# A change to a kernel

A Trainium2 kernel in Tile. Each change is traced through the code before it is run; then its result is given, and at the end why.

## The inputs

From the reference program:

~~~python
D_MODEL = 1024
BATCH = 1
SEQ = 1024
DEPTH = 1
N_META = 16
BLOCK = 128
MLA_HEADS = 8
QK_NOPE = 64
QK_ROPE = 32
V_HEAD = 64
Q_LORA = 256
KV_LORA = 128
ROPE_THETA = 10000.0
MLA_WIDTH = MLA_HEADS * V_HEAD
CONV_CH = 512
CONV_K = 31
CONV_WIDTH = CONV_CH
MIX_WIDTH = MLA_WIDTH + CONV_WIDTH
IN_COLS = 2 * CONV_CH + Q_LORA + KV_LORA + QK_ROPE
N_KEYS = 128
N_EXPERTS = N_KEYS * N_KEYS
PEER_HEADS = 8
PEER_DK = 128
PEER_DK_HALF = PEER_DK // 2
PEER_TOPK = 16
PEER_CHUNK = 128
NORM_EPS = 1e-6
kernel_name = "hymba_conformer_mla_peer_block"
_drawn_inputs = setup_inputs
def setup_inputs(seed: int = 0) -> dict:
    key = jax.random.key(seed)
    ks = jax.random.split(key, 24)
    f32 = jnp.float32
    L, D = DEPTH, D_MODEL
    def nrm(k, shape, scale):
        return jax.random.normal(k, shape, f32) * scale
    def gain(k, shape):
        return 1.0 + 0.02 * jax.random.normal(k, shape, f32)
    return {
        "x": jax.random.normal(ks[0], (BATCH, SEQ, D), f32),
        "meta": nrm(ks[1], (N_META, D), 1.0),
        "g_mix_norm": gain(ks[2], (L, D)),
        "w_in": nrm(ks[3], (L, D, IN_COLS), D ** -0.5),
        "g_q": gain(ks[4], (L, Q_LORA)),
        "w_uq": nrm(ks[5], (L, Q_LORA, MLA_HEADS * (QK_NOPE + QK_ROPE)), Q_LORA ** -0.5),
        "g_kv": gain(ks[6], (L, KV_LORA)),
        "w_ukv": nrm(ks[7], (L, KV_LORA, MLA_HEADS * (QK_NOPE + V_HEAD)), KV_LORA ** -0.5),
        "conv_w": nrm(ks[8], (L, CONV_K, CONV_CH), CONV_K ** -0.5),
        "conv_b": nrm(ks[9], (L, CONV_CH), 0.02),
        "g_conv_ln": gain(ks[10], (L, CONV_CH)),
        "b_conv_ln": nrm(ks[11], (L, CONV_CH), 0.02),
        "g_out_attn": gain(ks[12], (L, MLA_WIDTH)),
        "g_out_conv": gain(ks[13], (L, CONV_WIDTH)),
        "w_out": nrm(ks[14], (L, MIX_WIDTH, D), MIX_WIDTH ** -0.5),
        "g_ffn_norm": gain(ks[15], (L, D)),
        "peer_wq": nrm(ks[16], (L, D, PEER_HEADS * PEER_DK), D ** -0.5),
        "peer_keys": nrm(ks[17], (L, PEER_HEADS, 2, N_KEYS, PEER_DK_HALF), PEER_DK_HALF ** -0.5),
        "peer_u": nrm(ks[18], (L, N_EXPERTS, D), D ** -0.5),
        "peer_v": nrm(ks[19], (L, N_EXPERTS, D), (PEER_HEADS * PEER_TOPK) ** -0.5),
        "g_final": gain(ks[20], (D,)),
    }
def setup_inputs(seed=0):
    import zlib
    import numpy as np
    out = dict(_drawn_inputs(seed))
    spreads = {}
    factors = {'g_mix_norm': 2.895,
     'g_q': 5.579,
     'g_kv': 3.195,
     'conv_b': 2.904,
     'g_conv_ln': 13.796,
     'b_conv_ln': 14.235,
     'g_out_attn': 18.566,
     'g_out_conv': 18.527,
     'g_ffn_norm': 32.546,
     'g_final': 8.832}
    for name, (base, spread) in spreads.items():
        noise = np.random.default_rng([zlib.crc32(name.encode()), seed]).standard_normal(out[name].shape)
        drawn = base * np.exp(spread * noise) if base else spread * noise
        out[name] = __import__('jax').numpy.asarray(drawn.astype(out[name].dtype))
    for name, factor in factors.items():
        out[name] = (out[name] * factor).astype(out[name].dtype)
    return out
~~~

## The kernel

This version passes the check below. Parts that the changes do not touch are left out, as marked.

~~~python
import itertools
import math
from contextlib import ExitStack
from types import SimpleNamespace
import numpy as np
import concourse.bass as bass
import concourse.tile as tile
from concourse import mybir
from concourse._compat import with_exitstack
from concourse.masks import make_identity
F32 = mybir.dt.float32
F32R = mybir.dt.float32r
BF = mybir.dt.bfloat16
F16 = mybir.dt.float16
I32 = mybir.dt.int32
U32 = mybir.dt.uint32
AF = mybir.ActivationFunctionType
OP = mybir.AluOpType
AX = mybir.AxisListType
PSUM = bass.MemoryType.PSUM
DRAM = bass.MemoryType.DRAM
P = 128
D = 1024
KD = D // P
S = 1024
NM = 16
T = S + NM
NC = S // P
CH = 512
CK = 31
QL = 256
H = 8
DQ = 96
DN = 64
DR = 32
HF = DR // 2
DV = 64
LAT = 416
NK = 128
TK = 16
EPS = 1e-6
BIG = 3.0e38
BLOCKS = [(0, 1, 0, 8), (1, 1, 0, 4), (2, 2, 0, 2), (4, 4, 0, 1),
          (0, 1, 8, 8), (1, 1, 4, 4), (2, 1, 2, 3), (3, 1, 2, 2), (4, 1, 1, 2), (5, 3, 1, 1), (8, 8, 0, 1)]
NCAND = sum(na * nb for _, na, _, nb in BLOCKS)
NC1 = sum(na * nb for _, na, _, nb in BLOCKS[:4])
HB = 1
SC = [(0, 128), (128, 128), (256, 256), (512, 256), (768, 256)]
WMAX = max(n for _, n in SC)
NW = WMAX // P
TC = 260
SETS = [[-1, 0, 1], [2, 3, 4], [5, 6, 7]]
WT = 512
ORDER = "B1 C1 S1 B2 C2 T1 S2 B3 C3 T2 S3 B4 X0 C4 T3 E0 E1 Y0 S4 T4 E2 N0 E3 U3 G32 D0"
RATE = 1.1
CONV_POOL = [3]
GATHER = [0, 1, 2, 3]
DENSE = [4, 5, 6, 7]
ND = len(DENSE) * P
WRAW = 8
WRAW0 = 5
WS = 4
CSPLIT = 640
NG = 4
NPR = 5
TG = 32
TH = 8
GSCALE = 2.0 ** 14
STB = 3
ALP = [1, 3]
GEB = 3
UB = (4, 3)
XB = "c"
HACC = 1
RP = ['f', 'a', 'o']
PGT = "bs"
RSQRT_MAGIC = float(0x5F3759DF - 2 ** 22 - 2 ** 30)
@with_exitstack
def trunk_kernel(ctx, tc, x, meta, g_mix, w_ab, w_lat, g_q, w_uq, g_kv, w_ukv, conv_w, conv_b,
                 g_ln, b_ln, g_out, w_out, g_ffn, wq, keys, u_tab, v_tab, u_t, g_fin, cs, out):
    nc = tc.nc
    V, A, G, PE = nc.vector, nc.scalar, nc.gpsimd, nc.tensor
    RW = dict(reuse_waits="tile")
    const = ctx.enter_context(tc.tile_pool(name="const", bufs=1))
    dram = ctx.enter_context(tc.tile_pool(name="dram", bufs=1, space=DRAM))
    banks = {}
    def bank(name, shape=(P, 512), tag="c"):
        pool, n, t = banks[tag]
        return pool.tile(list(shape), F32, name=name, tag=t, bufs=n)
    def open_banks(pool, **tags):
        banks.update({t: (pool, n, t) for t, n in tags.items()})
    def bank_b(name, shape=(P, 512)):
        return bank(name, shape, "b")
    h_d = [dram.tile([P, D], F32, name=f"h_d{c}") for c in range(NC)]
    xn_d = [dram.tile([P, D], F32, name=f"xn_d{c}") for c in range(NC)]
    g_d = dram.tile([NK // NG, P, ND // TG, NG * TG], F32, name="g_d")
    q_d = [dram.tile([DQ, H, P], F32, name=f"q_d{c}") for c in range(NC)]
    k_d = [dram.tile([DQ, H, P], F32, name=f"k_d{c}") for c in range(NC)]
    v_d = [dram.tile([P, H, DV], F32, name=f"v_d{c}") for c in range(NC)]
    y_d = [dram.tile([P, CH], F32, name=f"y_d{c}") for c in range(NC)]
    km_d = dram.tile([DQ, H, NM], F32, name="km_d")
    vm_d = dram.tile([NM, H, DV], F32, name="vm_d")
    ident = const.tile([P, P], F32, name="ident")
    make_identity(nc, ident)
    ident_b = const.tile([P, P], BF, name="ident_b")
    V.tensor_copy(ident_b, ident)
    mask_b = const.tile([P, P], BF, name="mask_b")
    G.memset(mask_b, 0.0)
    G.affine_select(out=mask_b, in_=mask_b, pattern=[[-1, P]], compare_op=OP.is_ge, fill=-1e30,
                    base=0, channel_multiplier=1)
    iota_c = const.tile([P, NCAND, 8], F16, name="iota_c")
    G.iota(iota_c, pattern=[[1, NCAND], [0, 8]], base=0, channel_multiplier=0, allow_small_or_imprecise_dtypes=True)
    def load(pool, ap, shape, name):
        t = pool.tile(shape, F32, name=name)
        nc.sync.dma_start(t, ap)
        return t
    def load_bcast(t, ap):
        nc.sync.dma_start(t, bass.AP(tensor=ap.tensor, offset=ap.offset, ap=[[0, P], [1, t.shape[-1]]]))
        return t
    def rsqrt(ss, n, width, name):
        p = ss.shape[0]
        t = const.tile([P, 3, width], F32, name=name, tag=f"rs{width}", bufs=6)
        m, y, w = t[:p, 0], t[:p, 1], t[:p, 2]
        V.tensor_scalar(m, ss, -0.5 / n, -0.5 * EPS, op0=OP.mult, op1=OP.add)
        V.tensor_scalar(y.bitcast(I32), m.bitcast(I32), -0.5, RSQRT_MAGIC, op0=OP.mult, op1=OP.add)
        for _ in range(3):
            if width == 1:
                V.tensor_scalar(w, y, y, m, op0=OP.mult, op1=OP.mult)
            else:
                V.tensor_tensor(w, y, y, op=OP.mult)
                V.tensor_tensor(w, w, m, op=OP.mult)
            V.scalar_tensor_tensor(y, w, 1.5, y, op0=OP.add, op1=OP.mult)
        return y
    pow_c = const.tile([P, 2, 2], F32, name="pow_c")
    G.memset(pow_c[:, 0], EPS)
    G.memset(pow_c[:, 1], -0.5)
    def rsqrt_p(ms, name):
        p, w = ms.shape
        G.tensor_tensor(ms, ms, pow_c[:p, 0, :w], op=OP.add)
        G.tensor_tensor(ms, ms, pow_c[:p, 1, :w], op=OP.pow)
        return ms
    def sumsq(src, name, p=P, scale=1.0, pool=const):
        n = src.shape[-1]
        junk = pool.tile([P, D], BF, name=name + "j", tag="junk", bufs=1)
        ss = const.tile([P, 1], F32, name=name, tag="ss", bufs=8)
        A.activation(junk[:p, :n], src, AF.Square, accum_out=ss[:p], scale=scale)
        return ss[:p]
    def inv_rms(src, name):
        n = src.shape[-1]
        if name[0] in RP:
            return rsqrt_p(sumsq(src, name[0] + "s" + name[1:], P, n ** -0.5), name)
        return rsqrt(sumsq(src, name[0] + "s" + name[1:]), n, 1, name[0] + "r" + name[1:])
    def transpose_to(dst, src, m):
        PE.transpose(dst, src, ident[:m, :m])
    def split_w(pool, ap, shape, name, bufs, eng):
        nk, n = shape
        raw = pool.tile([P, WT], F32, name=name + "r", tag="wraw", bufs=4)
        hi = pool.tile([P, WT], F32R, name=name + "h", tag="whi", bufs=bufs)
        lo = pool.tile([P, WT], F32R, name=name + "l", tag="wlo", bufs=bufs)
        r, hh, ll = [t[:, :nk * n].rearrange("p (k n) -> p k n", n=n) for t in (raw, hi, lo)]
        nc.sync.dma_start(r, ap)
        A.activation(hh, r, AF.Copy)
        eng.tensor_tensor(ll, r, hh.bitcast(F32), op=OP.subtract)
        return hh, ll
    def load_w(pool, ap, shape, name):
        t = pool.tile([P, WT], F32, name=name, tag="wraw", bufs=dim.wraw)
        r = t.rearrange("p (k n) -> p k n", n=shape[1])[:, :shape[0]]
        nc.sync.dma_start(r, ap)
        return r
    def mm3(dst, lhs, rhs, first, last):
        for j, (l, r) in enumerate(((lhs[0], rhs[0]), (lhs[0], rhs[1]), (lhs[1], rhs[0]))):
            PE.matmul(dst, l, r, start=first and j == 0, stop=last and j == 2)
    def to_T(src, m, XT, c0, k0=0, nk=KD, bank=bank):
        for b in range(0, nk, 4):
            n = min(4, nk - b)
            tp = bank("tp")
            for j in range(n):
                transpose_to(tp[:, j * P:j * P + m], src[:m, (b + j) * P:(b + j + 1) * P], m)
            tv = tp.rearrange("p (k t) -> p k t", t=P)[:, :n, :m]
            if not isinstance(XT, (list, tuple)):
                A.activation(XT[:, k0 + b:k0 + b + n, c0:c0 + m], tv, AF.Copy)
                continue
            A.activation(XT[0][:, k0 + b:k0 + b + n, c0:c0 + m], tv, AF.Copy)
            V.tensor_tensor(XT[1][:, k0 + b:k0 + b + n, c0:c0 + m], tv,
                            XT[0][:, k0 + b:k0 + b + n, c0:c0 + m].bitcast(F32), op=OP.subtract)
    def col0(j):
        return 0 if j < 0 else NM + j * P
    def rows(j):
        return NM if j < 0 else P
    def phase_a():
        ax_ctx, aw_ctx = ExitStack(), ExitStack()
        ps_a = ExitStack()
        psa = ps_a.enter_context(tc.tile_pool(name="psa", bufs=1, space=PSUM, **RW))
        open_banks(psa, ac=2, ab=2, ap=3, aq=1)
        al = al_ctx.enter_context(tc.tile_pool(name="al", bufs=1, **RW))
        pj = al_ctx.enter_context(tc.tile_pool(name="pj", bufs=1, **RW))
        ax = ax_ctx.enter_context(tc.tile_pool(name="ax", bufs=1, **RW))
        aw = aw_ctx.enter_context(tc.tile_pool(name="aw", bufs=1, **RW))
        def r4(name):
            return al.tile([P, D], F32, name=name, tag="late", bufs=2)
        XT = [ax.tile([P, KD, T], F32R, name=f"hn{i}") for i in range(2)]
        gmix = load_bcast(aw.tile([P, D], F32, name="gmix"), g_mix)
        lats = {}
        def norm_in(j):
            m = rows(j)
            xt = r4(f"x{j}")
            nc.sync.dma_start(xt[:m], meta if j < 0 else x[j * P:(j + 1) * P])
            r = rsqrt_p(sumsq(xt[:m], f"xs{j}", m, D ** -0.5, al), f"xr{j}")
            V.scalar_tensor_tensor(xt[:m], xt[:m], r, gmix[:m], op0=OP.mult, op1=OP.mult)
            to_T(xt, m, XT, col0(j), bank=lambda n: bank(n, tag="ab"))
        def latent(si, js):
            pl = [bank(f"lat{j}", tag="ap") for j in js]
            for k in range(KD):
                w = split_w(aw, w_lat[:, k:k + 1], (1, LAT), f"wl{si}_{k}", WS, G)
                for i, j in enumerate(js):
                    c0, m = col0(j), rows(j)
                    mm3(pl[i][:m, :LAT], (XT[0][:, k, c0:c0 + m], XT[1][:, k, c0:c0 + m]),
                        (w[0][:, 0], w[1][:, 0]), k == 0, k == KD - 1)
            for i, j in enumerate(js):
                lats[j] = pj.tile([P, LAT], F32, name=f"l{j}", tag="lat", bufs=NC + 1)
                A.activation(lats[j][:rows(j)], pl[i][:rows(j), :LAT], AF.Copy)
        def project(j):
            m = rows(j)
            l = lats[j]
            ss = pj.tile([P, 2], F32, name=f"ls{j}", tag="ls", bufs=2)
            junk = al.tile([P, D], BF, name=f"lj{j}", tag="junk", bufs=1)
            A.activation(junk[:m, :QL], l[:m, :QL], AF.Square, accum_out=ss[:m, 0:1], scale=QL ** -0.5)
            A.activation(junk[:m, :P], l[:m, QL:QL + P], AF.Square, accum_out=ss[:m, 1:2], scale=P ** -0.5)
            r = rsqrt_p(ss[:m], f"lq{j}")
            V.tensor_scalar(l[:m, :QL], l[:m, :QL], r[:, 0:1], None, op0=OP.mult)
            V.tensor_scalar(l[:m, QL:QL + P], l[:m, QL:QL + P], r[:, 1:2], None, op0=OP.mult)
            tp = bank(f"lt{j}", tag="aq")
            for b in range(3):
                transpose_to(tp[:, b * P:b * P + m], l[:m, b * P:(b + 1) * P], m)
            lT = pj.tile([P, 3, P], F32, name=f"lT{j}", tag="lT", bufs=2)
            A.activation(lT[:, :, :m], tp.rearrange("p (k t) -> p k t", t=P)[:, :3, :m], AF.Copy)
            cst = pj.tile([P, DR], F32, name=f"cst{j}", tag="cst", bufs=2)
            nc.sync.dma_start(cst[:m], cs[col0(j):col0(j) + m])
            def rope(dst, src, nh):
                co = cst[:m, None, :HF].broadcast_to([m, nh, HF])
                sn = cst[:m, None, HF:].broadcast_to([m, nh, HF])
                t = pj.tile([P, 4, H, HF], F32, name="rt", tag="rt", bufs=1)
                x1, x2 = src[:, :, :HF], src[:, :, HF:]
                tt = [t[:m, q, :nh] for q in range(4)]
                V.tensor_tensor(tt[0], x1, co, op=OP.mult)
                V.tensor_tensor(tt[1], x2, sn, op=OP.mult)
                V.tensor_tensor(tt[2], x2, co, op=OP.mult)
                V.tensor_tensor(tt[3], x1, sn, op=OP.mult)
                V.tensor_tensor(dst[:, :, :HF], tt[0], tt[1], op=OP.subtract)
                V.tensor_tensor(dst[:, :, HF:], tt[2], tt[3], op=OP.add)
            def headsT(src, dst_d, name):
                ht = pj.tile([DQ, H, P], F32, name=name, tag="hT", bufs=2)
                for b in range(2):
                    tq = bank("tq", tag="ap")
                    for q in range(4):
                        transpose_to(tq[:DQ, q * P:q * P + m], src[:m, 4 * b + q], m)
                    A.activation(ht[:, 4 * b:4 * b + 4, :m], tq.rearrange("p (k t) -> p k t", t=P)[:DQ, :, :m], AF.Copy)
                nc.scalar.dma_start(dst_d, ht[:, :, :m])
            kf = pj.tile([P, H, DQ], F32, name=f"kf{j}", tag="qk", bufs=2)
            vt = pj.tile([P, H, DV], F32, name=f"vt{j}", tag="vt", bufs=1)
# ... lines 261 to 266 left out
            kr = pj.tile([P, 1, DR], F32, name=f"kr{j}", tag="kr", bufs=1)
# ... lines 268 to 271 left out
            if j >= 0:
                qf = pj.tile([P, H, DQ], F32, name=f"qf{j}", tag="qk", bufs=2)
# ... lines 274 to 280 left out
        def conv_v(b, c0, n, acc):
            for k in range(CK):
                hv = hist[b][:, NM + c0 + k:NM + c0 + k + n]
                if k == 0:
                    V.tensor_scalar(acc, hv, cw[:, b, 0:1], cb[:, b:b + 1], op0=OP.mult, op1=OP.add)
                else:
                    V.scalar_tensor_tensor(acc, hv, cw[:, b, k:k + 1], acc, op0=OP.mult, op1=OP.add)
        def conv_g(b, c0, n, acc, pool):
            acc2 = pool.tile([P, n], F32, name=f"odd{b}_{c0}", tag=f"odd{n}", bufs=1)
            for k in range(CK):
# ... lines 291 to 296 left out
                else:
                    tmp = pool.tile([P, n], F32, name=f"ct{b}_{k}", tag=f"ct{n}", bufs=2 if c0 else 4)
# ... lines 299 to 301 left out
        def conv_ln(j, accs):
# ... lines 303 to 305 left out
            st = al.tile([P, 8], F32, name=f"st{j}", tag="st", bufs=2)
# ... lines 307 to 327 left out
        A.activation(wukv, wukv, AF.Copy, scale=gkv[:, 0:1])
# ... lines 329 to 335 left out
        gln = load_bcast(al.tile([P, CH], F32, name="gln"), g_ln)
        bln = load_bcast(al.tile([P, CH], F32, name="bln"), b_ln)
        goc = load_bcast(al.tile([P, CH], F32, name="goc"), g_out[CH:])
        hist = [al.tile([P, 30 + T], F32, name=f"hist{b}") for b in range(4)]
# ... lines 340 to 342 left out
        for b in range(4):
            ws = [[split_w(aw, w_ab[4 * half + b, :, kk:kk + 4], (4, P), f"w{b}_{half}_{kk}", WS, G) for kk in (0, 4)]
                  for half in range(2)]
            for q in range(0, T, TC):
# ... lines 347 to 354 left out
                sg = aw.tile([P, TC], F32, name=f"sg{b}_{q}", tag="sg", bufs=2)
                A.activation(sg, pp[1][:, :TC], AF.Sigmoid)
                V.tensor_tensor(hist[b][:, 30 + q:30 + q + TC], pp[0][:, :TC], sg, op=OP.mult)
            a0 = al.tile([P, P], F32, name=f"first{b}")
# ... lines 359 to 366 left out
        late = al_ctx.enter_context(tc.tile_pool(name="late", bufs=1, **RW))
# ... lines 368 to 371 left out
        for b in range(4):
            a = (late if b in CONV_POOL else al).tile([P, S - P], F32, name=f"acc{b}")
# ... lines 374 to 382 left out
    def attend_first():
        qt = bp.tile([DQ, H, P], F32, name="qt0")
        nc.sync.dma_start(qt, q_d[0])
        kh = bp.tile([DQ, H, P], F32, name="kh0")
        nc.sync.dma_start(kh, k_d[0])
        vh = bp.tile([P, H, DV], F32, name="vh0")
        nc.sync.dma_start(vh, v_d[0])
        sm = bp.tile([P, H, NM], F32, name="sm0")
        t = bp.tile([P, 5, H], F32, name="ast0")
        oa = bp.tile([P, H, DV], F32, name="oa0")
# ... lines 393 to 397 left out
        for h0 in range(0, H, 4):
# ... lines 399 to 403 left out
            pr = bp.tile([P, 4, P], F32, name=f"pr0_{h0}", tag="pr", bufs=2)
            A.activation(pr, s, AF.Copy)
            m = bp.tile([P, 4], F32, name=f"mx0_{h0}", tag="mx", bufs=2)
# ... lines 407 to 417 left out
            pT = bp.tile([P, 4, P], F32, name=f"pT0_{h0}", tag="pT", bufs=2)
# ... lines 419 to 424 left out
    def attend(si):
        s0, n = SC[si]
        nt, t0 = n // P, s0 // P
        pms, st, oa, qT = [], [], [], []
        for j in range(nt):
            qt = bp.tile([DQ, H, P], F32, name=f"qT{si}_{j}", tag="qT", bufs=dim.nw)
# ... lines 431 to 435 left out
            sm = bp.tile([P, H, NM], F32, name=f"sm{si}_{j}", tag="sm", bufs=dim.nw)
            A.activation(sm, bm[:, :P].rearrange("p (h k) -> p h k", k=NM), AF.Copy)
            t = bp.tile([P, 5, H], F32, name=f"ast{si}_{j}", tag="ast", bufs=dim.nw)
            V.tensor_reduce(t[:, 0], sm, axis=AX.X, op=OP.max)
            pms.append(sm)
            st.append(t)
            oa.append(bp.tile([P, H, DV], F32, name=f"oa{si}_{j}", tag="oa", bufs=dim.nw))
        for h in range(H):
            kh = bp.tile([DQ, dim.nk, P], F32, name=f"kh{si}_{h}", tag="kh", bufs=2)
            if h % 2 == 0:
                vh2 = bp.tile([P, dim.nk, 2, DV], F32, name=f"vh{si}_{h}", tag="vh", bufs=2)
            for c in range(t0 + nt):
                nc.sync.dma_start(kh[:, c], k_d[c][:, h])
                if h % 2 == 0:
                    nc.sync.dma_start(vh2[:, c], v_d[c][:, h:h + 2])
            vh = vh2[:, :, h % 2]
            for j in range(nt):
                nb = t0 + j + 1
                pieces = [(b, min(nb, b + 4)) for b in range(0, nb, 4)]
                t = st[j]
                mx = bp.tile([P, 4], F32, name=f"mx{si}_{h}_{j}", tag="mx", bufs=4)
                sp = []
                for i, (b, e) in enumerate(pieces):
                    s = bank(f"sp{si}_{h}_{j}_{i}", tag="s")
                    PE.matmul(s[:, :(e - b) * P], qT[j][:, h], kh[:, b:e].rearrange("p c t -> p (c t)"),
                              start=True, stop=e < nb)
                    if e == nb:
                        PE.matmul(s[:, (nb - 1 - b) * P:(nb - b) * P], ident_b, mask_b, start=False, stop=True)
                    w = (e - b) * P
                    pr = bp.tile([P, min(4, dim.nk) * P], F32, name=f"pr{si}_{h}_{j}_{i}", tag="pr", bufs=NPR)
                    A.activation(pr[:, :w], s[:, :w], AF.Copy)
                    V.tensor_reduce(mx[:, i:i + 1], pr[:, :w], axis=AX.X, op=OP.max)
                    sp.append(pr)
# ... lines 469 to 474 left out
                for i, (b, e) in enumerate(pieces):
# ... lines 476 to 481 left out
                    pT = bp.tile([P, min(4, dim.nk), P], F32, name=f"pT{si}_{h}_{j}_{i}", tag="pT", bufs=3)
                    tv = tp[:, :w].rearrange("p (c t) -> p c t", t=P)
                    A.activation(pT[:, :e - b], tv, AF.Copy)
                    pTs.append(pT)
                po = bank_b(f"po{si}_{h}_{j}")
                for q in range(nb):
                    PE.matmul(po[:, :DV], pTs[q // 4][:, q % 4], vh[:, q], start=q == 0, stop=q == nb - 1)
                A.activation(oa[j][:, h], po[:, :DV], AF.Copy)
        return attend_out(si, pms, st, oa)
    def attend_out(si, pms, st, oa):
        s0, n = SC[si]
        nt, t0 = n // P, s0 // P
        MT = cp.tile([P, KD, dim.nw * P], F32, name=f"mt{si}", tag="mt", bufs=2)
        for j in range(nt):
            y = bp.tile([P, CH], F32, name=f"yl{si}_{j}", tag="yl", bufs=1)
            nc.sync.dma_start(y, y_d[t0 + j])
            to_T(y, P, MT, j * P, 4, 4, bank=bank_b)
            tp = bank_b("pmt")
            transpose_to(tp[:, :P], pms[j].rearrange("p h k -> p (h k)"), P)
            pmT = bp.tile([P, P], F32, name=f"pmT{si}_{j}", tag="pmT", bufs=1)
            A.activation(pmT, tp[:, :P], AF.Copy)
            pm = bank_b("pmo")
            PE.matmul(pm, pmT, v_m.rearrange("p h d -> p (h d)"), start=True, stop=True)
            t = st[j]
            V.tensor_tensor(t[:, 4], t[:, 1], t[:, 3], op=OP.add)
            if t0 + j >= 4:
                V.tensor_tensor(t[:, 4], t[:, 4], t[:, 2], op=OP.add)
            V.reciprocal(t[:, 4], t[:, 4])
            V.tensor_tensor(oa[j], oa[j], pm.rearrange("p (h d) -> p h d", d=DV), op=OP.add)
            V.tensor_tensor(oa[j], oa[j], t[:, 4, :, None].broadcast_to([P, H, DV]), op=OP.mult)
            of = oa[j].rearrange("p h d -> p (h d)")
            ra = inv_rms(of, f"a{si}_{j}")
            V.scalar_tensor_tensor(of, of, ra, goa, op0=OP.mult, op1=OP.mult)
            to_T(of, P, MT, j * P, 0, 4, bank=bank_b)
        return MT
    def mix_out(si, MT):
        s0, n = SC[si]
        nt, t0 = n // P, s0 // P
        hs = [cp.tile([P, D], F32, name=f"hs{si}_{j}", tag="hs", bufs=dim.nw) for j in range(nt)]
        for j in range(nt):
            nc.sync.dma_start(hs[j], x[(t0 + j) * P:(t0 + j + 1) * P])
        for nn in range(4):
            w = [load_w(cp, w_out[nn, :, 2 * kk:2 * kk + 2], (2, 256), f"wo{si}_{nn}_{kk}") for kk in range(4)]
            for j in range(nt):
                pb = bank(f"op{si}_{nn}_{j}")[:, :256]
                for k in range(KD):
                    PE.matmul(pb, MT[:, k, j * P:(j + 1) * P], w[k // 2][:, k % 2], start=k == 0, stop=k == KD - 1)
                hv = hs[j][:, nn * 256:(nn + 1) * 256]
                V.tensor_tensor(hv, hv, pb, op=OP.add)
        NT = cp.tile([P, KD, dim.nw * P], F32, name=f"nt{si}", tag="mt", bufs=2)
        for j in range(nt):
            c = t0 + j
            nc.scalar.dma_start(h_d[c], hs[j])
            r = inv_rms(hs[j], f"f{si}_{j}")
            V.scalar_tensor_tensor(hs[j], hs[j], r, gffn, op0=OP.mult, op1=OP.mult)
            nc.scalar.dma_start(xn_d[c], hs[j])
            to_T(hs[j], P, NT, j * P)
        sv = [sel.tile([P, H, 2, TK], F32, name=f"sv{si}_{j}", tag="sv", bufs=dim.nw) for j in range(nt)]
        sx = [sel.tile([P, H, 2, TK], U32, name=f"sx{si}_{j}", tag="sx", bufs=dim.nw) for j in range(nt)]
        for h in range(H):
            pb = bank(f"q{si}_{h}")
            for kk in range(0, KD, 4):
                w = load_w(cp, wq[h, :, kk:kk + 4], (4, P), f"wq{si}_{h}_{kk}")
                for k in range(4):
                    PE.matmul(pb[:, :n], w[:, k], NT[:, kk + k, :n], start=kk + k == 0, stop=kk + k == KD - 1)
            kbd = cp.tile([P, 2 * NK], F32, name=f"kbd{si}_{h}", tag="kbd", bufs=2)
            nc.sync.dma_start(kbd, keys[h])
            qp = cp.tile([P, dim.nw * P], F32, name=f"qp{si}_{h}", tag="qp", bufs=2)
            A.activation(qp[:, :n], pb[:, :n], AF.Copy)
            for j in range(nt):
                sb = bank(f"s{si}_{h}_{j}")
                PE.matmul(sb[:, :2 * NK], qp[:, j * P:(j + 1) * P], kbd, start=True, stop=True)
                s = cp.tile([P, 2, NK], F32, name=f"s_{si}_{h}_{j}", tag="s", bufs=2)
                A.activation(s, sb[:, :2 * NK].rearrange("p (a b) -> p a b", b=NK), AF.Copy)
                for p in range(2):
                    top16(sv[j][:, h, p], sx[j][:, h, p], s[:, p], NK)
        tops[si] = [(t0 + j, sv[j], sx[j]) for j in range(nt)]
    def top16(v, i, s, w):
        V.max(out=v[:, 0:8], in_=s)
        V.max_index(i[:, 0:8], v[:, 0:8], s)
        V.match_replace(out=s, in_to_replace=v[:, 0:8], in_values=s, imm_value=-BIG)
        V.max(out=v[:, 8:16], in_=s)
        V.max_index(i[:, 8:16], v[:, 8:16], s)
    chunks = [None] * NC
    MTs, tops, weights, picks = {}, {}, {}, {}
    def select(c, sv, sx):
        si = sel.tile([P, H, 2, TK], F32, name=f"si{c}", tag="sif", bufs=1)
        V.tensor_copy(si, sx)
        cand = sel.tile([P, H, NCAND], F32, name=f"cand{c}", tag="cand", bufs=1)
        cidx = sel.tile([P, H, NCAND], F32, name=f"cidx{c}", tag="cidx", bufs=1)
        V.tensor_scalar(si[:, :, 0], si[:, :, 0], float(NK), None, op0=OP.mult)
        o = 0
        for a0, na, b0, nb in BLOCKS:
            sh = [P, H, na, nb]
            for eng, dst, src in ((V, cand, sv), (G, cidx, si)):
                eng.tensor_tensor(dst[:, :, o:o + na * nb].rearrange("p h (a b) -> p h a b", b=nb),
                                  src[:, :, 0, a0:a0 + na, None].broadcast_to(sh),
                                  src[:, :, 1, None, b0:b0 + nb].broadcast_to(sh), op=OP.add)
            o += na * nb
        tv = sel.tile([P, H, TK], F32, name=f"tv{c}", tag="tv", bufs=1)
        ti = sel.tile([P, H, TK], U32, name=f"ti{c}", tag="ti", bufs=1)
        for h in range(H):
            top16(tv[:, h], ti[:, h], cand[:, h], NCAND)
        tf = sel.tile([P, H, TK], F16, name=f"tf{c}", tag="tf", bufs=1)
        V.tensor_copy(tf, ti)
        e = sel.tile([P, H, TK], F32, name=f"ef{c}", tag="ef", bufs=dim.nw)
        for h in range(0, H, HB):
            for i, n in enumerate((NC1, NCAND)):
                ks = slice(8 * i, 8 * i + 8)
                sh = [P, HB, n, 8]
                eq = sel.tile(sh, F16, name=f"eq{c}_{h}_{i}", tag=f"eq{i}", bufs=2)
                pr = sel.tile(sh, F32, name=f"ep{c}_{h}_{i}", tag=f"ep{i}", bufs=2)
                V.tensor_tensor(eq, tf[:, h:h + HB, None, ks].broadcast_to(sh), iota_c[:, None, :n].broadcast_to(sh), op=OP.is_equal)
                G.tensor_tensor(pr, eq, cidx[:, h:h + HB, :n, None].broadcast_to(sh), op=OP.mult)
                V.tensor_reduce(e[:, h:h + HB, ks], pr.rearrange("p h c k -> p h k c"), axis=AX.X, op=OP.add)
        g = sel.tile([P, H, TK], F32, name=f"gg{c}", tag="gg", bufs=dim.nw)
        gs = sel.tile([P, H], F32, name=f"gs{c}", tag="gs", bufs=1)
        V.tensor_tensor(g, tv, tv[:, :, 0:1].broadcast_to([P, H, TK]), op=OP.subtract)
        A.activation(g, g, AF.Exp)
        V.tensor_reduce(gs, g, axis=AX.X, op=OP.add)
        V.reciprocal(gs, gs)
        ef = e.rearrange("p h k -> p (h k)")
        if c in GATHER:
            gk = const.tile([P, H, TK], F32, name=f"gk{c}", tag="gk", bufs=len(GATHER))
            V.tensor_tensor(gk, g, gs[:, :, None].broadcast_to([P, H, TK]), op=OP.mult)
            ei = const.tile([P, P], I32, name=f"ei{c}", tag="ei", bufs=len(GATHER))
            V.tensor_copy(ei, ef)
            chunks[c] = (gk, ei)
        else:
            V.tensor_tensor(g, g, gs[:, :, None].broadcast_to([P, H, TK]), op=OP.mult)
        picks[c] = (ef, g)
    def turn(c):
        ef, g = picks[c]
        tp = bank(f"et{c}", (P, 4, P), "s" if c in DENSE else "c")
        transpose_to(tp[:, 0], ef, P)
        eT = const.tile([P, P], I32, name=f"eT{c}", tag="eT", bufs=5)
        V.tensor_copy(eT, tp[:, 0])
        if c in GATHER:
            chunks[c] += (eT,)
        else:
            transpose_to(tp[:, 1], g.rearrange("p h k -> p (h k)"), P)
            t = sel.tile([P, 4, P], F16, name=f"gd{c}", tag="gd", bufs=len(DENSE))
            A.activation(t[:, 0], tp[:, 1], AF.Copy, scale=GSCALE)
            V.scalar_tensor_tensor(t[:, 1], tp[:, 1], GSCALE, t[:, 0], op0=OP.mult, op1=OP.subtract)
            ii = sel.tile([P, 2, P], I32, name=f"ii{c}", tag="ii", bufs=1)
            V.tensor_scalar(ii[:, 0], eT, 7, None, op0=OP.logical_shift_right)
            V.tensor_scalar(ii[:, 1], eT, NK - 1, None, op0=OP.bitwise_and)
            V.tensor_copy(t[:, 2:4], ii)
            chunks[c] = t
    def gather_u(c):
        g, ei = chunks[c][:2]
        xn = gu.tile([P, D], F32, name=f"xn{c}", tag="xn", bufs=1)
        nc.sync.dma_start(xn, xn_d[c])
        dots = gu.tile([P, P], F32, name=f"dots{c}", tag="dots", bufs=2)
        weights[c] = dots
        for j in range(P):
            if j and j % 4 == 0:
                yield
            ug = gu.tile([P, D], F32, name=f"ug{c}_{j}", tag="ug", bufs=3)
            G.indirect_dma_start(out=ug, out_offset=None, in_=u_tab,
                                 in_offset=bass.IndirectOffsetOnAxis(ap=ei[:, j:j + 1], axis=0))
            junk = gu.tile([P, D], BF, name="ujunk", tag="ujunk", bufs=1)
# ... lines 644 to 647 left out
    def gather_v(c):
        g, ei, eT = chunks[c]
        tp = psv.tile([P, 4, P], F32, name=f"wt{c}", tag="gv", bufs=1)
        transpose_to(tp[:, 0], weights[c], P)
        wT = gp.tile([P, 4, 4, 8], F32, name=f"wT{c}", tag="wT", bufs=2)
        V.tensor_copy(wT.rearrange("p a b c -> p (a b c)"), tp[:, 0])
        acc = psv.tile([P, D], F32, name=f"gv{c}", tag="gv", bufs=1)
        for q in range(4):
            w = wd[q % 2]
            for old in ([q - 2] if q > 1 else [q + 2] if c != GATHER[0] else []):
                V.memset(w[:, :, 8 * old::33][:, :, :8], 0.0)
            V.tensor_copy(w[:, :, 8 * q::33][:, :, :8], wT[:, :, q])
            for i in range(8):
                vg = []
                for j in range(4):
                    t = 32 * j + 8 * q + i
                    vg.append(gp.tile([P, D], F32, name=f"vg{c}_{t}", tag="vg", bufs=7))
                    G.indirect_dma_start(out=vg[j], out_offset=None, in_=v_tab,
                                         in_offset=bass.IndirectOffsetOnAxis(ap=eT[:, t:t + 1], axis=0))
                for n in range(2):
# ... lines 668 to 672 left out
        ht = gp.tile([P, D], F32, name=f"ht{c}", tag="vg", bufs=7)
# ... lines 674 to 676 left out
    def gather_all():
        streams = [gather_u(GATHER[0])]
        for k in range(len(GATHER) + 1):
            for _ in itertools.zip_longest(*streams):
                yield
            streams = [gather_v(c) for c in GATHER[k:k + 1]] + [gather_u(c) for c in GATHER[k + 1:k + 2]]
    def finish(c, ht):
        r = inv_rms(ht, f"o{c}")
        V.scalar_tensor_tensor(ht, ht, r, gfin, op0=OP.mult, op1=OP.mult)
        nc.scalar.dma_start(out[c * P:(c + 1) * P], ht)
    def expand(ci):
        c = DENSE[ci]
        t = chunks[c]
        for q in range(P // TG):
            st = [ex.tile([P, NK // 2, TG], F32, name=f"st{c}_{q}_{i}", tag="st", bufs=STB) for i in range(2)]
            for r0 in range(0, TG, TH):
                def col(r):
                    return t[:, r, None, q * TG + r0:q * TG + r0 + TH].broadcast_to([P, NK, TH])
                one, two, ah, al = [ex.tile([P, NK, TH], F16, name=f"{n}{c}_{q}_{r0}", tag=n, bufs=b)
# ... lines 696 to 712 left out
    def dense_x():
        for ci, c in enumerate(DENSE):
            for hf in range(2):
                r = du.tile([P, 512], F32, name=f"xd{c}_{hf}", tag="ge", bufs=GEB)
                nc.sync.dma_start(r, xn_d[c][:, hf * 512:(hf + 1) * 512])
                to_T(r, P, XD, ci * P, 4 * hf, 4, bank=lambda n: bank(n, (P, 512), XB))
    def split(pool, ap, name, n, k, kr):
        raw = pool.tile([P, 512], F32, name=name + "r", tag=n + "r", bufs=kr)
        hi = pool.tile([P, 512], F32R, name=name + "h", tag=n + "h", bufs=k)
        lo = pool.tile([P, 512], F32R, name=name + "l", tag=n + "l", bufs=k)
        nc.sync.dma_start(raw, ap)
        A.activation(hi, raw, AF.Copy)
        V.tensor_tensor(lo, raw, hi.bitcast(F32), op=OP.subtract)
        return hi, lo
    def dense_u(i1, bank):
        pa = bank(f"pa{i1}")
        for hf in range(2):
            u = split(du, u_t[i1, :, 4 * hf:4 * hf + 4], f"u{i1}_{hf}", "u", UB[1], UB[0])
            for k in range(4):
                kd = 4 * hf + k
                mm3(pa, (u[0][:, k * P:(k + 1) * P], u[1][:, k * P:(k + 1) * P]),
                    (XD[0][:, kd], XD[1][:, kd]), kd == 0, kd == KD - 1)
        ge = du.tile([P, ND], F32, name=f"ge{i1}", tag="ge", bufs=GEB)
        A.activation(ge, pa, AF.Gelu)
        return ge
    def dense():
        dn = ctx.enter_context(tc.tile_pool(name="dn", bufs=1, **RW))
        psd = ctx.enter_context(tc.tile_pool(name="psd", bufs=1, space=PSUM, **RW))
        def pbank(name):
            return psd.tile([P, 512], F32, name=name, tag="act", bufs=2 + 1)
        acc = dn.tile([P, len(DENSE), D], F32, name="acc")
        if HACC:
            for ci, c in enumerate(DENSE):
                nc.sync.dma_start(acc[:, ci], h_d[c])
        done = 0
        for g in range(NK // NG):
            gt = dn.tile([P, ND // TG, NG, TG], F32, name=f"gt{g}", tag="gt", bufs=1)
            nc.sync.dma_start(gt.rearrange("p a b c -> p a (b c)"), g_d[g])
            W = []
            for b in range(NG):
                i1 = NG * g + b
                ge = ges.pop(0) if ges else dense_u(i1, pbank)
                gev = ge.rearrange("p (a t) -> p a t", t=TG)
                V.tensor_tensor(gev, gev, gt[:, :, b], op=OP.mult)
                wh = dn.tile([P, ND], F32R, name=f"wh{i1}", tag="wh", bufs=5)
                wl = dn.tile([P, ND], F32R, name=f"wl{i1}", tag="wl", bufs=4)
                A.activation(wh, ge, AF.Copy)
                V.tensor_tensor(wl, ge, wh.bitcast(F32), op=OP.subtract)
                W.append((wh, wl))
                while done < RATE * (i1 + 1):
                    next(steps, None)
                    done += 1
            for hf in range(2):
                vs = [split(dn, v_tab[(NG * g + b) * P:(NG * g + b + 1) * P, hf * 512:(hf + 1) * 512],
                            f"v{g}_{b}_{hf}", "v", 5, 4) for b in range(NG)]
                for ci in range(len(DENSE)):
                    pv = psd.tile([P, 512], F32, name=f"pv{g}_{hf}_{ci}", tag="pv", bufs=3)
                    for b in range(NG):
                        mm3(pv, (W[b][0][:, ci * P:(ci + 1) * P], W[b][1][:, ci * P:(ci + 1) * P]), vs[b], b == 0, b == NG - 1)
                    a = acc[:, ci, hf * 512:(hf + 1) * 512]
                    if g == 0 and not HACC:
                        V.tensor_copy(a, pv)
                    else:
                        V.tensor_tensor(a, a, pv, op=OP.add)
        for _ in steps:
            pass
        for ci, c in enumerate(DENSE):
            if HACC:
                finish(c, acc[:, ci])
                continue
            ht = gp.tile([P, D], F32, name=f"ht{c}", tag="vg", bufs=7)
            nc.sync.dma_start(ht, h_d[c])
            V.tensor_tensor(ht, ht, acc[:, ci], op=OP.add)
            finish(c, ht)
    dim = SimpleNamespace(nw=1, nk=1, wraw=WRAW0)
    al_ctx, cp_ctx, bp_ctx, ex_ctx, sel_ctx, ps_ctx = [ctx.enter_context(ExitStack()) for _ in range(6)]
    def attend_pool(side):
        pool = bp_ctx.enter_context(tc.tile_pool(name="bp", bufs=1, side=side, **RW))
        km = pool.tile([DQ, H, NM], F32, name="k_m")
        nc.sync.dma_start(km, km_d)
        vm = pool.tile([P, H, DV], F32, name="v_m")
        V.memset(vm, 0.0)
        for h in range(H):
            nc.sync.dma_start(vm[h * NM:(h + 1) * NM, h], vm_d[:, h])
        return pool, km, vm, load_bcast(pool.tile([P, CH], F32, name="goa"), g_out[:CH])
    def mix_pool(side):
        pool = cp_ctx.enter_context(tc.tile_pool(name="cp", bufs=1, side=side, **RW))
        return pool, load_bcast(pool.tile([P, D], F32, name="gffn"), g_ffn)
    def select_pool():
        return sel_ctx.enter_context(tc.tile_pool(name="sel", bufs=1, side="right", **RW))
    front = phase_a()
    next(front)
    gu = ctx.enter_context(tc.tile_pool(name="gu", bufs=1, side="right", **RW))
    ps = ps_ctx.enter_context(tc.tile_pool(name="ps0", bufs=1, space=PSUM, **RW))
    open_banks(ps, c=2, b=2, s=1, ap=2, aq=1)
    banks["ab"] = banks["b"]
    sel = select_pool()
    cp, gffn = mix_pool("right")
    bp, k_m, v_m, goa = attend_pool("left")
    MTs[0] = attend_first()
    mix_out(0, MTs[0])
    for t in tops[0]:
        select(*t)
        turn(t[0])
    for _ in front:
        pass
    for c_ in (bp_ctx, cp_ctx, sel_ctx, ps_ctx, al_ctx):
        c_.close()
    dim = SimpleNamespace(nw=NW, nk=NC, wraw=WRAW)
    psv = ctx.enter_context(tc.tile_pool(name="psv", bufs=1, space=PSUM, **RW))
    ps = ps_ctx.enter_context(tc.tile_pool(name="ps", bufs=1, space=PSUM, **RW))
    open_banks(ps, c=2, b=2, s=2)
    gp = ctx.enter_context(tc.tile_pool(name="gp", bufs=1, side="right", **RW))
    sel = select_pool()
    cp, gffn = mix_pool("left")
    bp, k_m, v_m, goa = attend_pool("right")
    gfin = load_bcast(gp.tile([P, D], F32, name="gfin"), g_fin)
    wd = [gp.tile([P, 4, 8 * 32], F32, name=f"wd{q}") for q in range(2)]
# ... lines 831 to 833 left out
    for step in ORDER.split():
        i = int(step[1:])
        if step[0] == "B":
            MTs[i] = attend(i)
        elif step[0] == "C":
            mix_out(i, MTs[i])
        elif step[0] == "S":
            for t in tops[i]:
                select(*t)
        elif step[0] == "T":
            for t in tops[i]:
                turn(t[0])
        elif step[0] == "X":
            bp_ctx.close()
            ex = ex_ctx.enter_context(tc.tile_pool(name="ex", bufs=1, side="right", **RW))
            io = ex.tile([P, NK, TH], F16, name="io")
            G.iota(io, pattern=[[1, NK], [0, TH]], base=0, channel_multiplier=0, allow_small_or_imprecise_dtypes=True)
        elif step[0] == "Y":
            cp_ctx.close()
            dx = ctx.enter_context(tc.tile_pool(name="dx", bufs=1, **RW))
            XD = (dx.tile([P, KD, ND], F32R, name="xdh"), dx.tile([P, KD, ND], F32R, name="xdl"))
            du = ctx.enter_context(tc.tile_pool(name="du", bufs=1, **RW))
            ges = []
        elif step[0] == "N":
            dense_x()
        elif step[0] == "U":
            ges += [dense_u(k, lambda n: bank(n, (P, 512), XB)) for k in range(i)]
        elif step[0] == "E":
            expand(i)
        elif step[0] == "D":
            ex_ctx.close()
            sel_ctx.close()
            ps_ctx.close()
            dense()
        else:
            for _ in range(i):
                next(steps)
def _layout(i):
    f = {k: np.ascontiguousarray(np.asarray(v)) for k, v in i.items()}
    c = np.ascontiguousarray
    def blocks(w, n):
        d, m = w.shape
        return c(w.reshape(d // P, P, m // n, n).transpose(2, 1, 0, 3))
    def cols(g):
        return c(g.reshape(-1, P).T)
    w_in = f["w_in"][0]
    keys = f["peer_keys"][0]
    kbd = np.zeros((2, 64, H, 2, NK), np.float32)
    for p in range(2):
        kbd[p, :, :, p, :] = keys[:, p].transpose(2, 0, 1)
    freq = np.float32(10000.0) ** (-np.arange(HF, dtype=np.float32) / np.float32(HF))
    ang = np.arange(T, dtype=np.float32)[:, None] * freq[None, :].astype(np.float32)
    cs = np.concatenate([np.cos(ang), np.sin(ang)], axis=1).astype(np.float32)
    return [
        f["x"][0], f["meta"], f["g_mix_norm"][0],
        blocks(w_in[:, :2 * CH], P), blocks(w_in[:, 2 * CH:], LAT)[0],
# ... lines 890 to 894 left out
        blocks(f["w_out"][0], 256), f["g_ffn_norm"][0], blocks(f["peer_wq"][0], P),
        c(kbd.reshape(P, H, 2 * NK).transpose(1, 0, 2)), f["peer_u"][0], f["peer_v"][0],
        c(f["peer_u"][0].reshape(NK, P, KD, P).transpose(0, 3, 2, 1)), f["g_final"], cs,
    ]
def kernel(**inputs):
# ... lines 900 to 905 left out
    for n, a in enumerate(_layout(inputs)):
        name = f"in_{n}_dram"
        arrays[name] = np.ascontiguousarray(a)
        args.append(nc.dram_tensor(name, a.shape, _mybir.dt.from_np(a.dtype), kind="ExternalInput").ap())
    args.append(nc.dram_tensor("out_0_dram", (S, D), _mybir.dt.float32, kind="ExternalOutput").ap())
    with _tile.TileContext(nc, schedule_with_timeline_sim=True) as tc:
        trunk_kernel(tc, *args)
    r = _run(nc, [arrays], core_ids=[0])
    return np.asarray(r.results[0]["out_0_dram"]).reshape(1, S, D)
~~~

## The check

Each version is built for the chip and then run in the instruction-level simulator with its race detector on. The run must end, and the outputs must be finite and agree with the reference within bounds. A version can fail by a data race, a semaphore race, a deadlock, NaN or inf, wrong values, a read of memory that it has not written, or a refusal by the build. The simulator fills memory that was never written with NaN and refuses most reads of bytes that still belong to an earlier tile. Tile gives a tile its slot at its first write; tiles of one tag take their slots in the order in which the code first writes them, while other ready work may be reordered; a deadlock over slots is found when the kernel is built. The race detector takes semaphore waits and drains, with what follows from them, as order. Queue order serves between TensorE's matmuls and transposes, except in the row-tile case below; on another engine it does not order a compute instruction's write after an earlier compute instruction's read, whatever the distance. It also counts as data races, when nothing orders them, two engines on one PSUM bank and 32-partition quadrant, reads included; two matmuls from different row tiles of one tiling mode into one bank and quadrant; and two Pool instructions in which different Q7 cores both read or both write the same 16 partitions, the cores being counted from each operand's start partition. A wait on an engine's compute instruction covers its earlier compute instructions. Most reads of SBUF or PSUM bytes last written under another tensor's name are refused, padding included.

## Change 1, to the kernel above

~~~diff
--- before.py
+++ after.py
@@ -51,7 +51,9 @@
 TC = 260
 SETS = [[-1, 0, 1], [2, 3, 4], [5, 6, 7]]
 WT = 512
-ORDER = "B1 C1 S1 B2 C2 T1 S2 B3 C3 T2 S3 B4 X0 C4 T3 E0 E1 Y0 S4 T4 E2 N0 E3 U3 G32 D0"
+LATE = [2]
+LTAG = "c"
+ORDER = "B1 C1 S1 B2 C2 T1 B3 C3 S3 L2 B4 X0 C4 T3 E0 E1 Y0 L3 S4 T4 E2 N0 E3 U3 G32 D0"
 RATE = 1.1
 CONV_POOL = [3]
 GATHER = [0, 1, 2, 3]
@@ -97,6 +99,7 @@
     q_d = [dram.tile([DQ, H, P], F32, name=f"q_d{c}") for c in range(NC)]
     k_d = [dram.tile([DQ, H, P], F32, name=f"k_d{c}") for c in range(NC)]
     v_d = [dram.tile([P, H, DV], F32, name=f"v_d{c}") for c in range(NC)]
+    qk_d = [dram.tile([P, H, P], F32, name=f"qk_d{c}") for c in range(NC)]
     y_d = [dram.tile([P, CH], F32, name=f"y_d{c}") for c in range(NC)]
     km_d = dram.tile([DQ, H, NM], F32, name="km_d")
     vm_d = dram.tile([NM, H, DV], F32, name="vm_d")
@@ -536,26 +539,45 @@
             V.scalar_tensor_tensor(hs[j], hs[j], r, gffn, op0=OP.mult, op1=OP.mult)
             nc.scalar.dma_start(xn_d[c], hs[j])
             to_T(hs[j], P, NT, j * P)
-        sv = [sel.tile([P, H, 2, TK], F32, name=f"sv{si}_{j}", tag="sv", bufs=dim.nw) for j in range(nt)]
-        sx = [sel.tile([P, H, 2, TK], U32, name=f"sx{si}_{j}", tag="sx", bufs=dim.nw) for j in range(nt)]
+        late = si in LATE
+        if not late:
+            top = [pick_tiles(t0 + j) for j in range(nt)]
         for h in range(H):
             pb = bank(f"q{si}_{h}")
             for kk in range(0, KD, 4):
                 w = load_w(cp, wq[h, :, kk:kk + 4], (4, P), f"wq{si}_{h}_{kk}")
                 for k in range(4):
                     PE.matmul(pb[:, :n], w[:, k], NT[:, kk + k, :n], start=kk + k == 0, stop=kk + k == KD - 1)
+            qp = cp.tile([P, dim.nw * P], F32, name=f"qp{si}_{h}", tag="qp", bufs=2)
+            A.activation(qp[:, :n], pb[:, :n], AF.Copy)
+            if late:
+                for j in range(nt):
+                    nc.scalar.dma_start(qk_d[t0 + j][:, h], qp[:, j * P:(j + 1) * P])
+                continue
             kbd = cp.tile([P, 2 * NK], F32, name=f"kbd{si}_{h}", tag="kbd", bufs=2)
             nc.sync.dma_start(kbd, keys[h])
-            qp = cp.tile([P, dim.nw * P], F32, name=f"qp{si}_{h}", tag="qp", bufs=2)
-            A.activation(qp[:, :n], pb[:, :n], AF.Copy)
             for j in range(nt):
-                sb = bank(f"s{si}_{h}_{j}")
-                PE.matmul(sb[:, :2 * NK], qp[:, j * P:(j + 1) * P], kbd, start=True, stop=True)
-                s = cp.tile([P, 2, NK], F32, name=f"s_{si}_{h}_{j}", tag="s", bufs=2)
-                A.activation(s, sb[:, :2 * NK].rearrange("p (a b) -> p a b", b=NK), AF.Copy)
-                for p in range(2):
-                    top16(sv[j][:, h, p], sx[j][:, h, p], s[:, p], NK)
-        tops[si] = [(t0 + j, sv[j], sx[j]) for j in range(nt)]
+                match(cp, t0 + j, h, qp[:, j * P:(j + 1) * P], kbd, *top[j], bank)
+        tops[si] = [(t0 + j, *top[j]) for j in range(nt)] if not late else None
+    def pick_tiles(c):
+        return (sel.tile([P, H, 2, TK], F32, name=f"sv{c}", tag="sv", bufs=dim.nw),
+                sel.tile([P, H, 2, TK], U32, name=f"sx{c}", tag="sx", bufs=dim.nw))
+    def match(pool, c, h, q, kbd, sv, sx, bank):
+        sb = bank(f"s{c}_{h}")
+        PE.matmul(sb[:, :2 * NK], q, kbd, start=True, stop=True)
+        s = pool.tile([P, 2, NK], F32, name=f"s_{c}_{h}", tag="s", bufs=2)
+        A.activation(s, sb[:, :2 * NK].rearrange("p (a b) -> p a b", b=NK), AF.Copy)
+        for p in range(2):
+            top16(sv[:, h, p], sx[:, h, p], s[:, p], NK)
+    def match_late(c):
+        top = pick_tiles(c)
+        for h in range(H):
+            q = sel.tile([P, P], F32, name=f"ql{c}_{h}", tag="ql", bufs=2)
+            nc.sync.dma_start(q, qk_d[c][:, h])
+            kbd = sel.tile([P, 2 * NK], F32, name=f"kl{c}_{h}", tag="kl", bufs=2)
+            nc.sync.dma_start(kbd, keys[h])
+            match(sel, c, h, q, kbd, *top, lambda n: bank(n, tag=LTAG))
+        return [(c, *top)]
     def top16(v, i, s, w):
         V.max(out=v[:, 0:8], in_=s)
         V.max_index(i[:, 0:8], v[:, 0:8], s)
@@ -840,6 +862,10 @@
         elif step[0] == "S":
             for t in tops[i]:
                 select(*t)
+        elif step[0] == "L":
+            for t in match_late(i):
+                select(*t)
+            turn(i)
         elif step[0] == "T":
             for t in tops[i]:
                 turn(t[0])
~~~

### Trace

1. The diff, hunk by hunk.
- Constants: `LATE = [2]`, `LTAG = "c"`, and a new ORDER. S2 and T2 go. `S3 L2` now follows C3, and `L3` stands between `Y0` and `S4`.
- DRAM: eight tiles `qk_d{c}` of [128, 8, 128] F32.
- `mix_out`: sv/sx come from `pick_tiles` in pool `sel` (tags "sv", "sx", bufs `dim.nw`). In the late case `qp` goes to `qk_d` and the head loop continues. Otherwise `match` does the old work.
- `match_late`: sel tags "ql", "kl" and "s", PSUM tag "c", and the same "sv"/"sx" tags.
- Step loop: `L` runs match_late, select and turn for one chunk.

2. Which chunks? SC[2] = (256, 256) gives nt = 2, t0 = 2, so chunks 2 and 3 are late. SC[3] gives chunks 4 and 5; SC[4] gives 6 and 7. L2 and L3 take chunk numbers, not SC indices: `match_late(i)` passes c = 2, then c = 3, and `turn(i)` is given the same number. S2 and T2 are gone, so `tops[2] = None` is never iterated. `top` is unbound in the late case, but the conditional expression does not evaluate it. The indexing holds.

3. Who writes the bytes that `qk_d[c][:, h]` gives? In C2, for h = 0..7 and j = 0, 1, `nc.scalar.dma_start(qk_d[t0 + j][:, h], qp[:, j * P:(j + 1) * P])` writes chunks 2 and 3, [128, 128] each. `A.activation(qp[:, :n], pb[:, :n], AF.Copy)` with n = 256 fills both halves first. Every head is covered under the same tensor name. The load in match_late is a DMA reading an earlier DMA's output; the Trainium skill (DMA: Bandwidth & Descriptors) says a shared queue does not order these and a completion semaphore must. These are tracked tiles, so the semaphore is generated. Chunks without a writer have no reader.

4. Legality in `match`: q [128, 128] and kbd [128, 256] are F32 in SBUF, and the output `sb[:, :256]` is 1 KiB in one bank. ScalarE evacuates to SBUF, and top16 runs on VectorE in SBUF. No operand changes engine or memory compared with the block it replaces.

5. Space: sel grows in the second half by ql 2 × 512, kl 2 × 1024 and s 2 × 1024 bytes, 5 KiB per partition. The bufs of some tiles of pool ex stand in lines left out, so a total cannot be formed. This stays open as a risk, with no finding.

6. Slots of "ef" and "gg" around `S3 L2`, with T3 later. dim.nw = 2. S3 writes ef4 and ef5; L2's select then needs a slot for ef2. The question is whether ef4 can be freed. Its only remaining reader is `transpose_to(tp[:, 0], ef, P)` in turn(4), into a bank of tag "s" behind B4's score banks. That transpose needs neither ef2 nor eT2, so it may be issued early if B4 can run. B4's `bm` bank is in a part left out: if it were of tag "c" it would queue behind et2, which needs ef2. With another tag the path is open. No verdict rests on this.

7. gg in the same place: g4 is read by the second transpose in turn(4), behind `V.tensor_copy(eT, tp[:, 0])` on the same bank. eT4 comes after eT2 in tag order, and eT2 needs ef2 but not gg2. ef2 comes free after the first transpose, so no cycle closes through gg by itself.

8. Tag "eT", bufs 5: the order is now 0, 1, 2, 4, 5, 3, 6, 7. The sixth, eT3, needs one free slot. eT4 and eT5 belong to dense chunks, last read by the `ii` shift and mask in their own turn. They come free without the gather, so this closes.

9. Slots of "sv" and "sx" in the second half, bufs 2. First writes in code order: chunk 1 in C1; 4 and 5 in C3; 2 in L2; 6 and 7 in C4; 3 in L3.
- L2: sx2 takes a slot that `V.tensor_copy(si, sx)` and the cand/cidx additions of select(4), in S3 before it, have released. Fine.
- C4: sx6 and sx7 need the slots of sx5 and sx2, both read by selects placed earlier in the code. Fine, given step 6.
- L3: sx3 is first written by `V.max_index(i[:, 0:8], v[:, 0:8], s)`, and sv3 by `V.max`. At that point sx6 and sx7 fill both slots. Their readers are in S4, which ORDER places after L3.

10. Can select(6) be pulled ahead of L3's matching? Its first operation is `V.tensor_copy(si, sx)` with `si` of tag "sif", bufs=1. The first writes of this tag come in code order: si2 in L2, then si3 in L3's select, then si6 and si7 in S4. So si6 may not be written before si3 has been written and released. si3 is the copy of sx3. The chain:
- sx3 needs a slot, held by sx6 or sx7.
- sx6 is released only after si6 has been copied from it, and sx7 after si7.
- si6 and si7 come after si3 in tag "sif".
- si3 reads sx3.

The cycle is closed.

11. Does sv offer a way round? sv6 is read by `eng.tensor_tensor(dst...)` with dst = cand, tag "cand", bufs=1. cand6 comes behind cand3, and cand3 reads sv3, which waits for the slot of sv6 or sv7. That is a second cycle of the same form. Could sx3 be written before sx6? No: C4 writes chunks 6 and 7 first in code, and within a tag that order is kept. Would another pool serve? `pick_tiles` allocates from the same `sel` with `bufs=dim.nw`, and dim.nw is NW = 256 // 128 = 2. Reordering other ready work cannot help, since every edge is data or tag order.

12. Remaining: PSUM tag "c" (2 banks) in match_late holds s3_0 and s3_1, each released by the ScalarE copy into `s`. In L3 the top16 that follows is already stuck on sv3, so ScalarE soon lacks an `s` slot as well. This adds to the stop and does not lift it.

13. Weighing: the cycle at L3 between sx3/sv3 and si6/cand6 rests on printed lines only and occurs on every schedule. The ef overhang of step 6 and the 5 KiB of step 5 are only possible. The forecast is that slot allocation finds no instruction able to go on once C4's picks are written and L3 asks for its own, so the build reports a deadlock.

Verdict before the run: it deadlocks (chance of passing: 4 in 100).

### Result

The version deadlocked.

~~~text
DeadlockException: Deadlock detected!
Tile xd5_1_10908 (needed by I-10909, InstDMACopy from kernel.py::739) is waiting for a slot of tag 'ge' of pool 'du' (bufs=3); all of that tag's slots are held by xd4_0_10881, xd4_1_10890, xd5_0_10899.
Tile sv3_9731 (needed by I-9741, InstMax from kernel.py::582) is waiting for a slot of tag 'sv' of pool 'sel' (bufs=2); all of that tag's slots are held by sv6_8342, sv7_8344.
Tile s_3_2_9775 (needed by I-9776, InstActivation from kernel.py::569) is waiting for a slot of tag 's' of pool 'sel' (bufs=2); all of that tag's slots are held by s_3_0_9739, s_3_1_9757.
Tile ql3_6_9841 (needed by I-9842, InstDMACopy from kernel.py::576) is waiting for a slot of tag 'ql' of pool 'sel' (bufs=2); all of that tag's slots are held by ql3_4_9805, ql3_5_9823.
Tile kl3_6_9843 (needed by I-9844, InstDMACopy from kernel.py::578) is waiting for a slot of tag 'kl' of pool 'sel' (bufs=2); all of that tag's slots are held by kl3_4_9807, kl3_5_9825.
Tile u1_1h_11508 (needed by I-11511, InstActivation from kernel.py::746) is waiting for a slot of tag 'uh' of pool 'du' (bufs=3); all of that tag's slots are held by u0_0h_11451, u0_1h_11469, u1_0h_11490.
Tile u3_1r_12590 (needed by I-12593, InstDMACopy from kernel.py::745) is waiting for a slot of tag 'ur' of pool 'du' (bufs=4); all of that tag's slots are held by u1_1r_11507, u2_0r_11528, u2_1r_11546, u3_0r_12572.
Tile s3_4_9809 (needed by I-9810, InstMatmult from kernel.py::567) is waiting for a slot of tag 'c' of pool 'ps' (bufs=2); all of that tag's slots are held by s3_2_9773, s3_3_9791.
If the tiles on a line above must be live at the same time, raise bufs= for their tag or give some of them another tag.
  line 937, in kernel: with _tile.TileContext(nc, schedule_with_timeline_sim=True) as tc:
~~~

## Trying a fix

Steps 9 to 11 found this: `sv3` waits for tag "sv" (bufs=2), held by `sv6` and `sv7`. The `s_3_2` and `s3_4` lines follow from it. A repair must write chunk 3's picks before C4's, but after T3, which frees ef4, ef5 and their weights.

~~~diff
--- before.py
+++ after.py
@@ -54,5 +54,5 @@
 LATE = [2]
 LTAG = "c"
-ORDER = "B1 C1 S1 B2 C2 T1 B3 C3 S3 L2 B4 X0 C4 T3 E0 E1 Y0 L3 S4 T4 E2 N0 E3 U3 G32 D0"
+ORDER = "B1 C1 S1 B2 C2 T1 B3 C3 S3 L2 B4 X0 T3 L3 C4 E0 E1 Y0 S4 T4 E2 N0 E3 U3 G32 D0"
 RATE = 1.1
 CONV_POOL = [3]
~~~

The "sv" order becomes 4, 5, 2, 3, 6, 7, and each pair is selected before its slots are needed again. The orders of "ef", "gg" and "eT" stay as they were, and no pool grows. L2 still relies on T3's transposes being issued early, which the failed build evidently got past. The left-out lines, and whatever the first deadlock hid in the expansion or dense part, remain the risk; passing is likely. Chance of passing: 83 in 100.

The patched version passed the check.

The pass confirms that the order of the picks was the fault and that the 5 KiB in `sel` fit; nothing was run on a chip. The patch cures it. Chunk 3 is no longer matched after C4, whose tag "c" banks now come behind et3. "A repair must write chunk 3's picks before C4's" is too strong: a tag of their own, given space, also breaks the cycle. L2 before T3 still leans on early transposes.

## Why change 1 failed

Tiles of one tag are first written in code order, by the stated check, and a slot comes free only after its tile's last reader. No holder's reader can free its slot if each of them must first write a tile that comes, in its own tag, behind a tile that the newcomer's data must fill. Before the change, each `S` step stood ahead of the next `C` step, so the old picks could be read before new ones needed their slots.

On a chip. The build stops while the instructions are being ordered, so no program exists and nothing reaches a chip.

The trace in hindsight. Steps 10 and 11 decided it, with step 9's count of slots. The sx half of the cycle is equally sound, though `V.max` on sv3 comes first and is the one reported.

Step 7 has a slip: "ef2 comes free after the first transpose". The slot which that transpose releases is ef4's, and ef2 is the tile waiting for it. The conclusion there is unaffected. Step 9 also has a slip at L2: `V.tensor_copy(si, sx)` alone releases the slot of sx4; the `cand` additions read sv, and the `cidx` additions read the copy `si`. Its count of slots stands.

Step 6 left open whether ef4 can be freed for ef2. The patched version still has L2 ahead of T3 and passed, so that path is open. Step 5's sum is right, 1024 + 2048 + 2048 = 5120 bytes, and the pass shows that it fits. Step 12's picture matches the reported waits on tags "s" and "c".

To carry over. When a change moves one chunk's production after another step that already fills a tag, count the live tiles against `bufs` and look where the holders' readers stand. If the readers of every holder write tiles that come, in some tag, behind a tile filled from the newcomer, the cycle is closed. The order of first writes is enough for that: the other tag need not have bufs=1.
